# A change to a kernel

A Trainium2 kernel in raw Bass. Each change is traced through the code before it is run; then its result is given, and at the end why.

## The inputs

From the reference program:

~~~python
D_MODEL = 1024
BATCH = 1
SEQ = 512
DEPTH = 4
N_MIXERS = 3
N_ATTN_LAYERS = (DEPTH + 2) // 3
N_CONV_LAYERS = (DEPTH + 1) // 3
N_POOL_LAYERS = DEPTH // 3
N_HEADS = 8
HEAD_DIM = D_MODEL // N_HEADS // 2
ROT_DIM = HEAD_DIM // 4
ROPE_THETA = 500000.0
Q_BLOCK = 128
LAMBDA_STD = 0.1
CONV_WIDTH = 31
POOL_WINDOWS = (2, 4, 8, 16)
N_POOL_GROUPS = len(POOL_WINDOWS)
POOL_GROUP = D_MODEL // N_POOL_GROUPS
D_FF = int(math.ceil(8 * D_MODEL / 3 / 256) * 256)
ALPHA = float((2 * DEPTH) ** 0.25)
BETA = float((8 * DEPTH) ** -0.25)
LN_EPS = 1e-5
kernel_name = 'hybrid_diffattn_conformer_pool_deepnorm'
_drawn_inputs = setup_inputs
def setup_inputs(seed: int = 0) -> dict:
    key = jax.random.key(seed)
    ks = jax.random.split(key, 24)
    D = D_MODEL
    f32 = jnp.float32
    nrm = lambda k, shape, s: jax.random.normal(k, shape, f32) * s
    return {
        'x': nrm(ks[0], (BATCH, SEQ, D), 1.0),
        'attn_wqkv': nrm(ks[1], (N_ATTN_LAYERS, D, 3 * D), D ** -0.5),
        'attn_wo': nrm(ks[2], (N_ATTN_LAYERS, D, D), BETA * D ** -0.5),
        'attn_lambda': nrm(ks[3], (N_ATTN_LAYERS, 4, HEAD_DIM), LAMBDA_STD),
        'attn_subln_g': 1.0 + nrm(ks[4], (N_ATTN_LAYERS, 2 * HEAD_DIM), 0.02),
        'conv_pw1_w': nrm(ks[5], (N_CONV_LAYERS, D, 2 * D), D ** -0.5),
        'conv_pw1_b': nrm(ks[6], (N_CONV_LAYERS, 2 * D), 0.02),
        'conv_dw_w': nrm(ks[7], (N_CONV_LAYERS, CONV_WIDTH, D), CONV_WIDTH ** -0.5),
        'conv_dw_b': nrm(ks[8], (N_CONV_LAYERS, D), 0.02),
        'conv_ln_g': 1.0 + nrm(ks[9], (N_CONV_LAYERS, D), 0.02),
        'conv_ln_b': nrm(ks[10], (N_CONV_LAYERS, D), 0.02),
        'conv_pw2_w': nrm(ks[11], (N_CONV_LAYERS, D, D), BETA * D ** -0.5),
        'conv_pw2_b': nrm(ks[12], (N_CONV_LAYERS, D), 0.02),
        'pool_w': nrm(ks[13], (N_POOL_LAYERS, N_POOL_GROUPS, POOL_GROUP, POOL_GROUP), BETA * POOL_GROUP ** -0.5),
        'pool_b': nrm(ks[14], (N_POOL_LAYERS, D), 0.02),
        'pool_scale': 1.0 + nrm(ks[15], (N_POOL_LAYERS, D), 0.1),
        'ffn_w13': nrm(ks[16], (DEPTH, D, 2 * D_FF), D ** -0.5),
        'ffn_w2': nrm(ks[17], (DEPTH, D_FF, D), BETA * D_FF ** -0.5),
        'ln1_g': 1.0 + nrm(ks[18], (DEPTH, D), 0.02),
        'ln1_b': nrm(ks[19], (DEPTH, D), 0.02),
        'ln2_g': 1.0 + nrm(ks[20], (DEPTH, D), 0.02),
        'ln2_b': nrm(ks[21], (DEPTH, D), 0.02),
    }
def setup_inputs(seed=0):
    import zlib
    import numpy as np
    out = dict(_drawn_inputs(seed))
    spreads = {}
    factors = {'attn_lambda': 5.94,
     'attn_subln_g': 22.256,
     'conv_pw1_b': 8.0,
     'conv_dw_b': 8.0,
     'conv_ln_g': 24.937,
     'conv_ln_b': 23.495,
     'conv_pw2_b': 4.548,
     'pool_b': 4.57,
     'pool_scale': 3.584}
    for name, (base, spread) in spreads.items():
        noise = np.random.default_rng([zlib.crc32(name.encode()), seed]).standard_normal(out[name].shape)
        drawn = base * np.exp(spread * noise) if base else spread * noise
        out[name] = __import__('jax').numpy.asarray(drawn.astype(out[name].dtype))
    for name, factor in factors.items():
        out[name] = (out[name] * factor).astype(out[name].dtype)
    return out
~~~

## The kernel

This version passes the check below. Parts that the changes do not touch are left out, as marked.

~~~python
import math
from contextlib import ExitStack
import numpy as np
import concourse.bass as bass
from concourse import mybir
D, SEQ, DEPTH = 1024, 512, 4
P = 128
KD = D // P
TB = SEQ // P
BANK = 512
HEADS, HD = 8, 64
ROT = HD // 4
# ... lines 13 to 16 left out
FC = DFF // P
# ... lines 18 to 76 left out
    for before in range(u - RING, -1, -1):
# ... lines 78 to 80 left out
def form_order():
    order = []
    for p in range(SEVENS):
        if p == 0:
            order += [(p, f) for f in ("A11", "A12", "S2", "S1", "S3")]
        else:
            order += [(p, "A11"), (p - 1, "A22"), (p - 1, "S4"), (p, "A12"), (p, "S2"), (p, "S1"), (p, "S3")]
# ... lines 88 to 90 left out
G_A1, G_S1, G_S23, G_A22, G_S4 = range(5)
FORM_GROUP = {"A11": G_A1, "A12": G_A1, "S1": G_S1, "S2": G_S23, "S3": G_S23, "A22": G_A22, "S4": G_S4}
FORM_PLACE = {"A11": (0, 0), "A12": (0, 1), "S2": (1, 0), "S3": (1, 1), "A22": (2, 0), "S4": (2, 1), "S1": (3, 0)}
T3, T1, T2, T4 = range(4)
# ... lines 95 to 118 left out
def build(nc, x, wqkv, wo, lam, pw1, cln_g, cln_b, pw2, pw2_b, pool_w, pool_b, pool_s, w13, w2, g1, b1, g2, b2,
# ... lines 120 to 194 left out
    t_raw = hid[:, (FC - 8) * SEQ:FC * SEQ].rearrange("p (f k n) -> p f k n", f=4, k=4)
# ... lines 196 to 238 left out
    t_raw_done, t_sum_done, t_hi_done, t_lo_done = sem("t_raw_done"), sem("t_sum_done"), sem("t_hi_done"), sem("t_lo_done")
# ... lines 240 to 242 left out
    u2_done, u3_done, c22_done, c21_done, c12_done = (sem("u2_done"), sem("u3_done"), sem("c22_done"), sem("c21_done"),
                                                       sem("c12_done"))
# ... lines 245 to 287 left out
    def _(sp):
# ... lines 289 to 317 left out
        def load_up(i):
            u0 = unit0[i, "up"]
            for c in range(FC):
                for h in range(2):
                    u = u0 + 2 * c + h
                    src = by_columns(w13[i], h * DFF + c * P)
                    if SEVEN_FROM <= c - 2 < SEVEN_TO:
                        p = SEVENS * i + c - 2 - SEVEN_FROM
                        sp.wait_ge(form_lo[G_S4], p + 1)
                        sp.wait_ge(form_lo[G_S1], p + 1)
# ... lines 328 to 330 left out
        def load_down(i):
            u0 = unit0[i, "down"]
            sp.wait_ge(form_lo[G_S4], SEVENS * (i + 1) - 1)
            sp.wait_ge(form_lo[G_S1], SEVENS * (i + 1) - 1)
# ... lines 335 to 337 left out
            sp.wait_ge(form_lo[G_S1], SEVENS * (i + 1))
# ... lines 339 to 355 left out
        for i in range(DEPTH):
# ... lines 357 to 363 left out
            elif mixer == "convolution":
# ... lines 365 to 377 left out
    def _(pool):
# ... lines 379 to 386 left out
        for i in range(DEPTH):
            mixer = MIXER[i % 3]
            for half, (g, b) in enumerate(((g1, b1), (g2, b2))):
# ... lines 390 to 404 left out
                if half == 1:
                    pool.wait_ge(xT_hi_done, turned_before(n + 1))
                    pool.wait_ge(xT_lo_done, turned_before(n + 1))
                    for p in range(SEVENS):
# ... lines 409 to 414 left out
                        if m:
                            pool.wait_ge(form_lo[G_S23], m)
# ... lines 417 to 462 left out
    def _(act):
        def split_w(u, i=None, scale=RING):
            r = u % RING
            step = 0 if i is None else i * scale
            turns = 0 if i is None else i * (16 * (scale // RING))
            act.wait_ge(raw_loaded[r], turns + loaded(u))
            if slot_user_before(u) is not None:
                act.wait_ge(w_used, step + (slot_user_before(u) + 1))
            nc.scalar.activation(weight_hi(u), raw[:, r, :], ACT.Copy).then_inc(w_hi_done, 1)
        def split_a(src, slot):
            nc.scalar.activation(a_hi[:, slot, :], src, ACT.Copy).then_inc(a_hi_done, 1)
        def transposed(b, s):
            t = order_of(b - 1)[s]
            act.wait_ge(xT_ready, TB * b + s + 1)
            src = ps[:, 2 * t:2 * t + 2, :].rearrange("p b (k n) -> p (b k) n", n=P)
            if to_pooling(b):
                nc.scalar.activation(pT[:, :, t * P:(t + 1) * P], src, ACT.Copy).then_inc(pT_done, 1)
            else:
                nc.scalar.activation(xT_hi[:, :, t * P:(t + 1) * P], src, ACT.Copy).then_inc(xT_hi_done, 1)
        def up(i, stage, n, func, bias, beside=None):
            u0, g0, bank = unit0[i, stage], gated_before(i, stage), up_bank(i, stage)
            which = 0 if stage == "up" else 1
            last_done = (lambda: None)
            def pair(c, it=None):
                for k in range(1 if c == 0 else 0, 2):
                    split_w(u0 + 2 * c + LEAD + k, it)
                if beside and c:
                    beside(c - 1)
                step = 0 if it is None else it * RING
                act.wait_ge(w_used, step + (u0 + 2 * c + which + 1))
                if g0 + c >= 2:
                    act.wait_ge(gated, (0 if it is None else it * 2) + (g0 + c - 1))
                kind = dict(bias=bias(c)) if bias else {}
                nc.scalar.activation(gate[:, c % 2, :], ps[:, bank + 2 * (c % 2) + which, :], func, **kind).then_inc(gate_done, 1)
            def activated(c):
                act.wait_ge(w_used, u0 + 2 * c + which + 1)
                if g0 + c >= 2:
                    act.wait_ge(gated, g0 + c - 1)
                nc.scalar.activation(gate[:, c % 2, :], ps[:, bank + 2 * (c % 2) + which, :], func).then_inc(gate_done, 1)
            def turned_hi(r):
                act.wait_ge(t_sum_done, 4 * i + r + 1)
                nc.scalar.activation(t_hi[:, (T3, T1, T2, T4)[r], :, :], t_raw[:, (T3, T1, T2, T4)[r], :, :], ACT.Copy).then_inc(t_hi_done, 1)
            def form_high(p, g):
                m, (ug, uu) = SEVENS * i + p, seven_units(i, p)
                top, low = raw[:, ug % RING, :], raw[:, uu % RING, :]
                if g == G_A1:
                    act.wait_ge(raw_loaded[ug % RING], loaded(ug))
                    free, src, to = "A12", top, w_hi[:, seven_slot(i, 0), :]
                elif g == G_S1:
                    act.wait_ge(form_sum, 4 * m + 1)
                    free, src, to = "S1", low[:, 0:BANK], form(w_hi, i, "S1")
                elif g == G_S23:
                    act.wait_ge(form_sum, 4 * m + 3)
                    free, src, to = "S3", s23[:, :, :].rearrange("p h n -> p (h n)"), w_hi[:, seven_slot(i, 1), :]
                elif g == G_A22:
                    act.wait_ge(raw_loaded[uu % RING], loaded(uu))
                    free, src, to = "A22", low[:, BANK:2 * BANK], form(w_hi, i, "A22")
                else:
                    act.wait_ge(form_sum, 4 * m + 4)
                    free, src, to = "S4", top[:, BANK:2 * BANK], form(w_hi, i, "S4")
                if p:
                    act.wait_ge(form_used, used(i, p - 1, free))
                else:
                    act.wait_ge(w_used, u0 + 2 * SEVEN_FROM - RING + {"A12": 1, "S3": 2, "A22": 3, "S4": 3, "S1": 4}[free])
                nc.scalar.activation(to, src, ACT.Copy).then_inc(form_hi[g], 1)
            def keep_first(p):
                act.wait_ge(form_used, used(i, p, "A11"))
                if p == 0:
                    act.wait_ge(w_used, u0 + 2 * SEVEN_FROM)
                if p > 1:
                    act.wait_ge(c21_done, SEVENS * i + p - 1)
                nc.scalar.activation(sums_kept(i)[0][:, p % 2, :], ps[:, seven_bank(i), 0:HALF], ACT.Copy).then_inc(kept, 1)
            def first_tokens(p):
                c = SEVEN_FROM + p
                act.wait_ge(form_used, used(i, p, "A12"))
                act.wait_ge(gated, g0 + c - 1)
                nc.scalar.activation(gate[:, c % 2, 0:HALF], ps[:, seven_bank(i), 0:HALF], func).then_inc(head_done, 1)
            def last_tokens(p):
                c = SEVEN_FROM + p
                act.wait_ge(c12_done, SEVENS * i + p + 1)
                nc.scalar.activation(gate[:, c % 2, HALF:SEQ], gate[:, c % 2, HALF:SEQ], func).then_inc(gate_done, 1)
            if bias is None:
                split_w(u0 + AHEAD + 1)
                form_high(0, G_A1)
                activated(0)
                keep_first(0)
                form_high(0, G_S23)
                for r in range(4):
                    turned_hi(r)
                activated(1)
                form_high(0, G_S1)
                form_high(0, G_A22)
                form_high(0, G_S4)
                first_tokens(0)
                for p in range(1, SEVENS):
                    form_high(p, G_A1)
                    form_high(p, G_S1)
                    form_high(p, G_S23)
                    keep_first(p)
                    form_high(p, G_A22)
                    form_high(p, G_S4)
                    last_tokens(p - 1)
                    first_tokens(p)
                after, last = u0 + 2 * SEVEN_TO, SEVENS - 1
                act.wait_ge(form_used, used(i, last, "A12"))
                split_w(after)
                act.wait_ge(form_used, used(i, last, "S1"))
                act.wait_ge(gated, g0 + 1)
                split_a(hid[:, 0:SEQ], 0)
                act.wait_ge(form_used, used(i, last, "S3"))
                split_w(after + 1)
                act.wait_ge(gated, g0 + 2)
                split_a(hid[:, SEQ:2 * SEQ], 1)
                last_tokens(last)
                act.wait_ge(form_used, used(i, last, "S4"))
                act.wait_ge(gated, g0 + n)
            else:
                for c in range(n):
                    pair(c)
        def down(i, stage, n, base, arrived):
            u0 = unit0[i, stage]
            def chunk(c, it=None):
                arrived(c, it)
                if c >= RING:
                    act.wait_ge(w_used, (0 if it is None else it * RING) + (u0 + c - RING + 1))
                src = hid[:, base + c * SEQ:base + (c + 1) * SEQ] if it is None else \
                    hid[:, bass.ds(it * (RING * SEQ) + (base + c * SEQ), SEQ)]
                split_a(src, c % RING)
            body = n - TAIL - LEAD
            for c in range(body % RING):
                split_w(u0 + c + LEAD)
                chunk(c + LEAD)
            k = body % RING
            if body >= RING:
                with act.Fori(0, body // RING) as it:
                    for c in range(k, k + RING):
                        split_w(u0 + c + LEAD, it)
                        chunk(c + LEAD, it)
            for c in range(body, body + TAIL):
                split_w(u0 + c + LEAD)
                chunk(c + LEAD)
        def blocks(i, half):
            b = 2 * i + half + 1
            def squares(s):
                t = order_of(b - 1)[s]
                act.wait_ge(mean_ready, TB * (b - 1) + s + 1)
                nc.scalar.activation(ps[:, 2 * t:2 * t + 2, :], x_nat[:, t, :].rearrange("p (b n) -> p b n", b=2), ACT.Square,
                                     bias=neg_mean[:, s % 2:s % 2 + 1], accum_out=sq_sum[:, s % 2:s % 2 + 1]).then_inc(sq_done, 1)
            if b == 2 * DEPTH:
                for s in range(TB):
                    squares(s)
                return
            if to_pooling(b):
                act.wait_ge(a_lo_done, chunks_before(i, "down") + FC)
            elif half or MIXER[i % 3] != "pooling":
                for k in range(AHEAD):
                    split_w(next_unit(i, half) + k)
            squares(0)
            for s in range(TB):
                if s < TB - 1:
                    squares(s + 1)
                if s == TB - 1 and to_pooling(b):
                    for k in range(AHEAD):
                        split_w(next_unit(i, half) + k)
                elif s == TB - 1:
                    split_w(next_unit(i, half) + AHEAD)
                transposed(b, s)
        transposed(0, 0)
        split_w(0)
        transposed(0, 1)
        for k in range(1, AHEAD + 1):
            split_w(k)
        transposed(0, 2)
        transposed(0, 3)
        heads = 0
        for i in range(DEPTH):
# ... lines 639 to 744 left out
            elif mixer == "convolution":
# ... lines 746 to 784 left out
    def _(dve):
# ... lines 786 to 816 left out
        def normalise(i, half, s, last_unit, onward):
# ... lines 818 to 822 left out
            elif mixer == "pooling":
# ... lines 824 to 922 left out
        for i in range(DEPTH):
# ... lines 924 to 1040 left out
            elif mixer == "convolution":
# ... lines 1042 to 1069 left out
                x_at, y_at = 0, 0
                for c in range(KD):
                    for k in range(1 if c == 0 else 0, 2):
                        split_w(u0 + 2 * c + LEAD + k)
                    if c == 1:
                        dve.wait_ge(gated, g0 + 1)
                        for m in range(ALONE):
                            tap(0, m)
                        x_at = ALONE
                    if c == KD - 1:
                        glued(c)
                    if c >= 2:
                        dve.wait_ge(gated, g0 + c)
                        for m in range(PACE):
                            tap(1, y_at + m)
                            tap(0, x_at + m)
                        x_at, y_at = x_at + PACE, y_at + PACE
                    if c < KD - 1:
                        glued(c)
                dve.wait_ge(gated, g0 + KD)
                while y_at < totals[1]:
                    tap(1, y_at)
                    y_at += 1
                    if x_at < totals[0]:
                        tap(0, x_at)
                        x_at += 1
                def centred(s, t):
                    dve.wait_ge(conv_ready, s + 1)
                    for h in range(2):
                        st = nc.vector.bn_stats(stats[:, s % 2, h, :], ps[:, 2 * t + h, :])
                    link(st)
                    link(nc.vector.bn_aggr(mean_var[:, s % 2, :], stats[:, s % 2, :, :].rearrange("p h n -> p (h n)")))
                    nc.vector.tensor_scalar(var_eps[:, s % 2:s % 2 + 1], mean_var[:, s % 2, 1:2], EPS, None, ALU.add).then_inc(cvar_done, 1)
                    if s == 0:
                        dve.wait_ge(mix_loaded, 48)
                    nc.vector.scalar_tensor_tensor(z_nat(t), ps[:, 2 * t:2 * t + 2, :].rearrange("p b n -> p (b n)"),
                                                   mean_var[:, s % 2, 0:1], cln_g_rows, ALU.subtract, ALU.mult).then_inc(ccentred, 1)
                def scaled(s, t):
                    dve.wait_ge(crstd_done, s + 1)
                    dve.wait_ge(ccentred, s + 1)
                    nc.vector.scalar_tensor_tensor(z_nat(t), z_nat(t), rstd[:, s % 2:s % 2 + 1], cln_b_rows,
                                                   ALU.mult, ALU.add).then_inc(cnormed, 1)
                def back_lo(s, t):
                    dve.wait_ge(chi_done, s + 1)
                    src = ps[:, 2 * t:2 * t + 2, :].rearrange("p b (k n) -> p (b k) n", n=P)
                    at = slice(t * P, (t + 1) * P)
                    nc.vector.tensor_tensor(xT_lo[:, :, at], src, xT_hi[:, :, at].bitcast(f32), ALU.subtract).then_inc(clo_done, 1)
                w0 = unit0[i, "pw2"]
                for s, t in enumerate(ORDER):
                    centred(s, t)
                    scaled(s, t)
                    if s:
                        back_lo(s - 1, ORDER[s - 1])
                    if s == 1:
                        for c in range(LEAD, RING):
                            split_w(w0 + c)
                back_lo(TB - 1, ORDER[TB - 1])
                for c in range(RING, KD):
                    split_w(w0 + c)
                blocks(i, 0, unit0[i, "pw2"] + KD - 1)
            else:
                blocks(i, 0, None)
            u0, g0 = unit0[i, "up"], gated_before(i, "up")
            bank = up_bank(i, "up")
            def pair(c, it=None):
                for k in range(1 if c == 0 else 0, 2):
                    split_w(u0 + 2 * c + LEAD + k, it)
                dve.wait_ge(gate_done, (0 if it is None else it * 2) + (g0 + c + 1))
                dve.wait_ge(w_used, (0 if it is None else it * RING) + (u0 + 2 * c + 2))
                dst = hid[:, c * SEQ:(c + 1) * SEQ] if it is None else hid[:, bass.ds(it * (2 * SEQ) + c * SEQ, SEQ)]
                nc.vector.tensor_tensor(dst, gate[:, c % 2, :], ps[:, bank + 2 * (c % 2) + 1, :], ALU.mult).then_inc(gated, 1)
            def gating(c):
                dve.wait_ge(gate_done, g0 + c + 1)
                dve.wait_ge(w_used, u0 + 2 * c + 2)
                nc.vector.tensor_tensor(hid[:, c * SEQ:(c + 1) * SEQ], gate[:, c % 2, :], ps[:, bank + 2 * (c % 2) + 1, :], ALU.mult).then_inc(gated, 1)
            def tokens_whole():
                turns = turned_before(2 * i + 2)
                dve.wait_ge(xT_hi_done, turns)
                dve.wait_ge(xT_lo_done, turns)
                for r, (k0, at) in enumerate(((4, HALF), (0, HALF), (0, 0), (4, 0))):
# ... lines 1150 to 1162 stand in the diff
            def turned_lo(r):
                dve.wait_ge(t_hi_done, 4 * i + r + 1)
                nc.vector.tensor_tensor(t_lo[:, LOW_PLACE[r], :, :], t_raw[:, r, :, :], t_hi[:, r, :, :].bitcast(f32), ALU.subtract).then_inc(t_lo_done, 1)
            def form_low(p, g):
                m, (ug, uu) = SEVENS * i + p, seven_units(i, p)
                top, low = raw[:, ug % RING, :], raw[:, uu % RING, :]
                dve.wait_ge(form_hi[g], m + 1)
                if g == G_A1:
                    src, hi, to = top, w_hi[:, seven_slot(i, 0), :], w_lo[:, seven_slot(i, 0), :]
                elif g == G_S23:
                    src, hi, to = s23[:, :, :].rearrange("p h n -> p (h n)"), w_hi[:, seven_slot(i, 1), :], w_lo[:, seven_slot(i, 1), :]
                else:
                    f = {G_S1: "S1", G_A22: "A22", G_S4: "S4"}[g]
                    src = {G_S1: low[:, 0:BANK], G_A22: low[:, BANK:2 * BANK], G_S4: top[:, BANK:2 * BANK]}[g]
                    hi, to = form(w_hi, i, f), form(w_lo, i, f)
                nc.vector.tensor_tensor(to, src, hi.bitcast(f32), ALU.subtract).then_inc(form_lo[g], 1)
            X, Y, Z = seven_bank(i), seven_bank(i) + 1, seven_bank(i) + 2
            firsts, (u2, u3) = sums_kept(i)[0], (sums_kept(i)[1][:, h, :] for h in range(2))
            def make_u2(p):
                dve.wait_ge(kept, SEVENS * i + p + 1)
                dve.wait_ge(form_used, used(i, p, "S2"))
                nc.vector.tensor_tensor(u2, firsts[:, p % 2, :], ps[:, Y, 0:HALF], ALU.add).then_inc(u2_done, 1)
            def make_u3_c22(p):
                c = SEVEN_FROM + p
                dve.wait_ge(form_used, used(i, p, "S3"))
                nc.vector.tensor_tensor(u3, firsts[:, p % 2, :], ps[:, Y, 0:HALF], ALU.add).then_inc(u3_done, 1)
                dve.wait_ge(u3_done, SEVENS * i + p + 1)
                nc.vector.tensor_tensor(hid[:, c * SEQ + HALF:(c + 1) * SEQ], u3, ps[:, Z, 0:HALF], ALU.add).then_inc(c22_done, 1)
            def make_c21(p):
                c = SEVEN_FROM + p
                dve.wait_ge(form_used, used(i, p, "A22"))
                nc.vector.tensor_tensor(hid[:, c * SEQ:c * SEQ + HALF], firsts[:, p % 2, :], ps[:, Y, 0:HALF], ALU.add).then_inc(c21_done, 1)
            def make_c12(p):
                c = SEVEN_FROM + p
                dve.wait_ge(form_used, used(i, p, "S4"))
                dve.wait_ge(u2_done, SEVENS * i + p + 1)
                nc.vector.tensor_tensor(gate[:, c % 2, HALF:SEQ], u2, ps[:, Z, 0:HALF], ALU.add).then_inc(c12_done, 1)
            def gating_seven(p):
                c = SEVEN_FROM + p
                dve.wait_ge(gate_done, g0 + c + 1)
                dve.wait_ge(c21_done, SEVENS * i + p + 1)
                dve.wait_ge(c22_done, SEVENS * i + p + 1)
                both = hid[:, c * SEQ:(c + 1) * SEQ]
                nc.vector.tensor_tensor(both, gate[:, c % 2, :], both, ALU.mult).then_inc(gated, 1)
            split_w(u0 + AHEAD + 1)
            tokens_whole()
# ... lines 1209 to 1223 stand in the diff
                form_low(p, G_S1)
                form_low(p, G_S23)
                make_c21(p - 1)
                form_low(p, G_A22)
                make_c12(p - 1)
                form_low(p, G_S4)
                gating_seven(p - 1)
                make_u2(p)
            after, last = u0 + 2 * SEVEN_TO, SEVENS - 1
            split_w(after)
            split_a(hid[:, 0:SEQ], 0, chunks_before(i, "down") + 1)
            make_u3_c22(last)
            split_w(after + 1)
            if to_pooling(2 * i + 2):
                dve.wait_ge(form_lo[G_S23], SEVENS * (i + 1))
                nc.vector.memset(zeros[:, :], 0.0).then_inc(zeroed, 1)
            make_c21(last)
            split_a(hid[:, SEQ:2 * SEQ], 1, chunks_before(i, "down") + 2)
            make_c12(last)
            gating_seven(last)
            down(i, "down", FC, 0)
            blocks(i, 1, unit0[i, "down"] + FC - 1)
    @block.tensor
    def _(pe):
        def exact(dst, lhs, rhs, start, stop, check=False):
            nc.tensor.matmul(dst, lhs[0], rhs[0], start=start, stop=False, skip_group_check=check)
            nc.tensor.matmul(dst, lhs[0], rhs[1], start=False, stop=False, skip_group_check=check)
            return nc.tensor.matmul(dst, lhs[1], rhs[0], start=False, stop=stop, skip_group_check=check)
        def split_ready(u, it=None):
            step = 0 if it is None else it * RING
            pe.wait_ge(w_hi_done, step + (u + 1))
            pe.wait_ge(w_lo_done, step + (u + 1))
        def up_unit(u, bank, it=None, part=None):
            if not part:
                split_ready(u, it)
            ks = range(KD) if part is None else range(part * KD // 4, (part + 1) * KD // 4)
            for k in ks:
                w = [x[:, k * P:(k + 1) * P] for x in (weight_hi(u), weight_lo(u))]
                m = exact(ps[:, bank, :], w, (xT_hi[:, k, :], xT_lo[:, k, :]), k == 0, k == KD - 1)
            if part in (None, 3):
                m.then_inc(w_used, 1)
        def up_columns(u, bank, at):
            split_ready(u)
            for k in range(KD):
                w = [x[:, k * P:(k + 1) * P] for x in (weight_hi(u), weight_lo(u))]
                m = exact(ps[:, bank, at], w, (xT_hi[:, k, at], xT_lo[:, k, at]), k == 0, k == KD - 1)
            return m
        def up(i, stage, n, first_down=None):
            u0, g0, bank = unit0[i, stage], gated_before(i, stage), up_bank(i, stage)
            b = 2 * i + (stage == "up")
            def pair(c, it=None):
                if g0 + c >= 2:
                    pe.wait_ge(gated, (0 if it is None else it * 2) + (g0 + c - 1))
                for s in range(2):
                    up_unit(u0 + 2 * c + s, bank + 2 * (c % 2) + s, it)
            turned(b)
            for k in range(AHEAD + 1):
                up_columns(u0 + k, bank + k, second_half(b)).then_inc(w_used, 1)
            X, Y, Z = seven_bank(i), seven_bank(i) + 1, seven_bank(i) + 2
            def tokens(f, k):
                if f in ("A11", "A12", "S4"):
                    k0, at = {"A11": (0, 0), "A12": (4, 0), "S4": (4, HALF)}[f]
                    return xT_hi[:, k0 + k, at:at + HALF], xT_lo[:, k0 + k, at:at + HALF]
                r = {"A22": T4, "S1": T1, "S2": T2, "S3": T3}[f]
                return t_hi[:, r, k, :], t_lo[:, LOW_PLACE[r], k, :]
            def product(p, f):
                m, g = SEVENS * i + p, FORM_GROUP[f]
                pe.wait_ge(form_hi[g], m + 1)
                pe.wait_ge(form_lo[g], m + 1)
                if f == "A11" and p:
                    pe.wait_ge(head_done, m)
# ... lines 1295 to 1306 stand in the diff
                    pe.wait_ge(u3_done, m + 1)
                elif f == "S4":
                    pe.wait_ge(c22_done, m + 1)
                dst = ps[:, {"A11": X, "A12": X, "S1": Z, "S4": Z}.get(f, Y), 0:HALF]
                hi, lo = form(w_hi, i, f), form(w_lo, i, f)
                for k in range(4):
                    at = slice(k * P, (k + 1) * P)
                    x_hi, x_lo = tokens(f, k)
                    ms = [nc.tensor.matmul(dst, hi[:, at], x_hi, start=k == 0 and f in ("A11", "S1", "S2"), stop=False, skip_group_check=True),
                          nc.tensor.matmul(dst, hi[:, at], x_lo, start=False, stop=False, skip_group_check=True),
                          nc.tensor.matmul(dst, lo[:, at], x_hi, start=False, stop=k == 3, skip_group_check=True)]
                    if k == 0 and (p, f) == (SEVENS - 1, "A11"):
                        for m, done in zip(ms, (w_hi_done, w_lo_done, w_used)):
                            m.then_inc(done, 2 * SEVENS)
                ms[-1].then_inc(form_used, 1)
            if stage == "up":
                order = form_order()
                product(*order[0])
                up_unit(u0 + AHEAD + 1, bank + AHEAD + 1)
                for p, f in order[1:-2]:
                    product(p, f)
                first_down(0)
                for p, f in order[-2:]:
                    product(p, f)
                first_down(1)
            else:
                up_unit(u0 + AHEAD + 1, bank + AHEAD + 1)
                for c in range(2, n):
                    pair(c)
        def down_block(acts, u, t, start, stop, half=None):
            lhs = [a[:, t * P:(t + 1) * P] for a in acts]
            for h in range(2):
                m = exact(ps[:, 2 * t + h, :], lhs, [w[:, h * BANK:(h + 1) * BANK] for w in (weight_hi(u), weight_lo(u))], start, stop)
            return m
        def chunk_ready(n, it=None):
            step = 0 if it is None else it * RING
            pe.wait_ge(a_hi_done, step + n)
            pe.wait_ge(a_lo_done, step + n)
        def turn(b, s):
            t = order_of(b - 1)[s]
            if b:
                pe.wait_ge(x_new, TB * (b - 1) + s + 1)
            else:
                pe.wait_ge(x_loaded[t], 16)
            for k in range(KD):
                m = nc.tensor.transpose(ps[:, 2 * t + k // 4, (k % 4) * P:(k % 4 + 1) * P], x_nat[:, t, k * P:(k + 1) * P], ident)
            m.then_inc(xT_ready, 1)
        def pool_turn(b, t):
            pe.wait_ge(x_new, TB * (b - 1) + t + 1)
            for h in range(2):
                for k in range(4):
                    c = 4 * h + k
                    g = c // (KD // GROUPS)
                    lo = g * P if t else B_FIRST + g * P
                    m = nc.tensor.matmul(ps[:, 2 * t + h, k * P:(k + 1) * P], x_nat[:, t, c * P:(c + 1) * P], band[:, lo:lo + P],
                                         start=k == 0, stop=k == 3 and t == 0)
                for k in range(4 if t else 0):
                    c = 4 * h + k
                    g = c // (KD // GROUPS)
                    m = nc.tensor.matmul(ps[:, 2 * t + h, k * P:k * P + EDGE], x_nat[:, t - 1, c * P:(c + 1) * P],
                                         band_edge[:, g * EDGE:(g + 1) * EDGE], start=False, stop=k == 3)
            m.then_inc(xT_ready, 1)
        def turned(b):
            pe.wait_ge(xT_hi_done, turned_before(b + 1))
            pe.wait_ge(xT_lo_done, turned_before(b + 1))
        def v_block(u0, c, t):
            return down_block((xT_hi[:, c, :], xT_lo[:, c, :]), u0 + c, t, c == 0, c == KD - 1)
        def ahead(b, k):
            i, stage = b // 2, "up" if b % 2 else UNITS[MIXER[b // 2 % 3]][0][0]
            u0 = unit0[i, stage]
            if stage == "v":
                split_ready(u0 + k)
                for s, t in enumerate(order_of(b - 1)[:2]):
                    if k == 0:
                        pe.wait_ge(xT_hi_done, turned_before(b) + s + 1)
                        pe.wait_ge(xT_lo_done, turned_before(b) + s + 1)
                    v_block(u0, k, t)
            else:
                if k == 0:
                    pe.wait_ge(xT_hi_done, turned_before(b) + 2)
# ... lines 1387 to 1394 left out
        def down(i, stage, n):
# ... lines 1396 to 1404 left out
            def second_down():
                pe.wait_ge(head_done, SEVENS * (i + 1))
                pe.wait_ge(c21_done, SEVENS * (i + 1))
                pe.wait_ge(c12_done, SEVENS * (i + 1))
# ... lines 1409 to 1424 left out
        def down_end(i, stage, n):
# ... lines 1426 to 1432 left out
            for s, t in enumerate(order_of(b - 1)):
# ... lines 1434 to 1455 left out
                elif s in (1, 2) and b < 2 * DEPTH:
# ... lines 1457 to 1470 left out
        for i in range(DEPTH):
            mixer = MIXER[i % 3]
            if mixer == "attention":
# ... lines 1474 to 1524 left out
                def values(j, c, it):
# ... lines 1526 to 1528 left out
                    elif c == 0 and j == HEADS - 1:
                        pe.wait_ge(oT_done, H0 + HEADS - 2)
                    elif c == 0 and H0 + j:
# ... lines 1532 to 1644 left out
            elif mixer == "convolution":
# ... lines 1646 to 1817 left out
~~~

## The check

Each version is built for the chip and then run in the instruction-level simulator with its race detector on. The run must end, and the outputs must be finite and agree with the reference within bounds. A version can fail by a data race, a semaphore race, a deadlock, NaN or inf, wrong values, a read of memory that it has not written, or a refusal by the build. The simulator fills memory that was never written with NaN and refuses most reads of bytes that still belong to an earlier tile.

## Change 1, to the kernel above

~~~diff
--- before.py
+++ after.py
@@ -1150,13 +1150,15 @@
                     nc.vector.tensor_tensor(t_raw[:, r, :, :], xT_hi[:, k0:k0 + 4, at:at + HALF].bitcast(f32),
                                             xT_lo[:, k0:k0 + 4, at:at + HALF].bitcast(f32), ALU.add).then_inc(t_raw_done, 1)
             def token_sums():
-                r22, r12, r11, r21 = (t_raw[:, r, :, :] for r in range(4))
+                r22, r12, r11 = (t_raw[:, r, :, :] for r in range(3))
                 dve.wait_ge(t_raw_done, 4 * i + 2)
                 nc.vector.tensor_tensor(r22, r22, r12, ALU.subtract).then_inc(t_sum_done, 1)
                 dve.wait_ge(t_raw_done, 4 * i + 3)
                 nc.vector.tensor_tensor(r12, r12, r11, ALU.subtract).then_inc(t_sum_done, 1)
                 dve.wait_ge(t_sum_done, 4 * i + 2)
                 nc.vector.tensor_tensor(r11, r22, r11, ALU.add).then_inc(t_sum_done, 1)
+            def last_sum():
+                r11, r21 = (t_raw[:, r, :, :] for r in (2, 3))
                 dve.wait_ge(t_raw_done, 4 * i + 4)
                 dve.wait_ge(t_sum_done, 4 * i + 3)
                 nc.vector.tensor_tensor(r21, r21, r11, ALU.subtract).then_inc(t_sum_done, 1)
@@ -1209,15 +1211,17 @@
             form_low(0, G_A1)
             token_sums()
             form_low(0, G_S23)
+            turned_lo(T2)
+            turned_lo(T1)
+            form_low(0, G_S1)
             gating(0)
-            for r in range(3):
-                turned_lo(r)
-            form_low(0, G_S1)
+            turned_lo(T3)
+            make_u2(0)
+            last_sum()
             gating(1)
-            turned_lo(3)
             form_low(0, G_A22)
             form_low(0, G_S4)
-            make_u2(0)
+            turned_lo(T4)
             for p in range(1, SEVENS):
                 form_low(p, G_A1)
                 make_u3_c22(p - 1)
@@ -1295,12 +1299,15 @@
                 elif f == "A12":
                     pe.wait_ge(kept, m + 1)
                 elif f == "S2":
-                    pe.wait_ge(t_lo_done, 4 * i + 3)
+                    pe.wait_ge(t_lo_done, 4 * i + 1)
                     if p:
                         pe.wait_ge(c21_done, m)
-                elif f == "S1" and p:
-                    pe.wait_ge(c12_done, m)
+                elif f == "S1":
+                    pe.wait_ge(t_lo_done, 4 * i + 2)
+                    if p:
+                        pe.wait_ge(c12_done, m)
                 elif f == "S3":
+                    pe.wait_ge(t_lo_done, 4 * i + 3)
                     pe.wait_ge(u2_done, m + 1)
                 elif f == "A22":
                     pe.wait_ge(t_lo_done, 4 * (i + 1))
~~~

### Trace

1. The hunks in order.
 - `token_sums` loses its fourth subtraction, which becomes `last_sum`. It touches `t_raw` slots 2 and 3, `t_raw_done` and `t_sum_done`.
 - The VectorE prologue of the Strassen-like phase is reordered: `turned_lo(T2)`, `turned_lo(T1)`, `form_low(0, G_S1)`, `gating(0)`, `turned_lo(T3)`, `make_u2(0)`, `last_sum()`, `gating(1)`, `form_low(0, G_A22)`, `form_low(0, G_S4)`, `turned_lo(T4)`. It touches `t_lo`, `t_lo_done`, `gated`, `u2_done` and `form_lo`.
 - TensorE's `product` changes its `t_lo_done` thresholds: S2 waits for 4i+1, S1 for 4i+2, S3 for 4i+3. A22 keeps 4(i+1).
 - ScalarE's block is not in the diff.

2. Operands and names. `T3, T1, T2, T4 = range(4)` gives T3=0, T1=1, T2=2, T4=3. `tokens_whole` fills slot 0 with (4, HALF), slot 1 with (0, HALF), slot 2 with (0, 0) and slot 3 with (4, 0). The new unpacking `for r in range(3)` names slots 0, 1, 2 as r22, r12, r11. `(2, 3)` names r11 and r21 as before. Shapes and engines are unchanged, and every name exists.

3. Do the new `t_lo_done` thresholds match the new order of increments? VectorE increments for T2, T1, T3, T4. After the first, at 4i+1, slot T2 is ready, and S2 reads T2 through `"S2": T2`. After the second T1 is ready, and S1 reads T1. After the third T3 is ready, and S3 reads T3. A22 reads T4 and waits for all four. All increments come from VectorE in its queue order, which the Trainium skill's TensorE page gives as strict FIFO for this engine. The thresholds are consistent. `LOW_PLACE` stands in lines left out, so its slot sharing is not judged.

4. Does `turned_lo` in the order 2, 1, 0 read slots of `t_hi` that are filled? `turned_lo(r)` waits `t_hi_done, 4 * i + r + 1`. ScalarE's loop `for r in range(4): turned_hi(r)` fills slots 0, 1, 2, 3 in order. For r=2 the wait is for 4i+3, so slots 0 to 2 are filled; for r=1 and r=0 the waits are met already. Reading is covered.

5. What does ScalarE need for those fills? `turned_hi(r)` has `act.wait_ge(t_sum_done, 4 * i + r + 1)`. At i=0 the waits are for 1, 2, 3 and 4. The shortened `token_sums` issues three increments, so `t_sum_done` is 3 when it ends. The first three `turned_hi` calls pass, and `turned_lo(T2)` and `turned_lo(T1)` on VectorE pass behind them. The fourth, `turned_hi(3)`, needs 4.

6. Where does the fourth increment now come from? In the printed lines only `last_sum` gives it: `nc.vector.tensor_tensor(r21, r21, r11, ALU.subtract).then_inc(t_sum_done, 1)`. On VectorE it stands after `form_low(0, G_S1)`, `gating(0)`, `turned_lo(T3)` and `make_u2(0)`. Can VectorE pass all of these while ScalarE stands at `turned_hi(3)`?

7. The first is `form_low(0, G_S1)`, with `dve.wait_ge(form_hi[g], m + 1)`. At i=0, p=0, m=0 it needs `form_hi[G_S1]` at 1. The increment is in ScalarE's `form_high`: `nc.scalar.activation(to, src, ACT.Copy).then_inc(form_hi[g], 1)`. ScalarE's order for p=0 is:
 - `form_high(0, G_A1)`, `activated(0)`, `keep_first(0)`, `form_high(0, G_S23)`;
 - `for r in range(4): turned_hi(r)`;
 - `activated(1)`, then `form_high(0, G_S1)`.
 So `form_high(0, G_S1)` stands behind `turned_hi(3)` in ScalarE's program.

8. The values at the stop, for i=0: `t_sum_done` = 3, `t_hi_done` = 3, `form_hi[G_S1]` = 0. ScalarE waits for `t_sum_done` >= 4. VectorE waits for `form_hi[G_S1]` >= 1. Each engine has its own instruction stream, and the wait stands in it ahead of the later instruction. ScalarE cannot reach `form_high(0, G_S1)`, and VectorE cannot reach `last_sum`. The cycle is closed by these two engines alone.

9. Could another increment free it? `form_hi[G_S1]` is raised on the printed lines only by `form_high(p, G_S1)`, and the p ≥ 1 calls come later on ScalarE. The first up stage, at i=0, has no earlier layer from which a surplus could stem; the values are cumulative with 4 sums and `SEVENS` forms per layer. TensorE and GpSimd only wait on these or feed `form_sum`, which `form_high` needs as well. The old order placed the whole of `token_sums`, with four increments, ahead of the first `turned_lo` and of `form_low(0, G_S1)`, so ScalarE's loop could run out; the split removed that.

10. The rest, briefly. `gating(0)` needs `gate_done` from `activated(0)`, which precedes the turned loop on ScalarE, so that call alone would pass. `make_u2(0)` needs `kept` from `keep_first(0)`, also earlier, and `form_used` for S2, whose forms and `t_lo` slot come before it. `gating(1)` needs `gate_done` from `activated(1)`, behind `turned_hi(3)`, and stands after `last_sum`, so it adds no second cycle. S3 waits `u2_done`, and `make_u2(0)` would precede it.

11. Is there an earlier fault of another kind? `last_sum` writes slot 3 and reads slot 2 after waits on `t_raw_done` 4i+4 and `t_sum_done` 4i+3. `turned_hi(2)` only reads slot 2. The three sums in `token_sums` keep their waits: `t_sum_done` 4i+2 still stands before r11 is rewritten. Up to the stop, what these sums read is ordered after its writes by these waits, and no unwritten bytes appear.

12. Weighing. Thresholds and slots agree, and the tile math is unchanged. The cycle between `turned_hi(3)` on ScalarE and `form_low(0, G_S1)` on VectorE depends on no timing and arises in the first layer's up stage. The forecast is that the run stops there and does not end.

Verdict before the run: it deadlocks (chance of passing: 3 in 100).

### Result

The version deadlocked.

~~~text
DeadlockException: Deadlock detected!
simulate(): machine quiescent with 10 timeline(s) still parked — deadlock:
  Core 0: ACT waits for DVE, DVE waits for ACT.
  The program has branches, so an instruction said to be still to come may never run.
  Core 0: ACT is stuck at I-2662 (Activation, kernel.py:504): t_sum_done (Sem178) is 3 and must be >= 4. DVE I-6336 (TensorTensor, kernel.py:1164) would add 1, but comes 7 instructions after I-6325, where DVE is stuck; 12 more instructions would add to it.
  Core 0: DVE is stuck at I-6325 (TensorTensor, kernel.py:1180): form_hi1 (Sem186) is 0 and must be >= 1. ACT I-2667 (Activation, kernel.py:527) would add 1, but comes 3 instructions after I-2662, where ACT is stuck; 79 more instructions would add to it.
  Core 0: PE is stuck at I-11801 (EventSemaphore, just before kernel.py:1322): form_hi1 (Sem186) is 0 and must be >= 1. ACT I-2667 (Activation, kernel.py:527) would add 1, but comes 3 instructions after I-2662, where ACT is stuck; 79 more instructions would add to it.
  Core 0: SP is stuck at I-225 (EventSemaphore, just before kernel.py:328): form_lo4 (Sem194) is 0 and must be >= 1. DVE I-6343 (TensorTensor, kernel.py:1180) would ad
~~~

## Trying a fix

Steps 5 to 8 found this fault. ACT's stop at line 504, with `t_sum_done` 3 of 4, is `turned_hi(3)`; DVE's at line 1180, with `form_hi1` 0 of 1, is `form_low(0, G_S1)`. `last_sum` must precede that call.

~~~diff
--- before.py
+++ after.py
@@ -1214,9 +1214,9 @@
             turned_lo(T2)
             turned_lo(T1)
+            last_sum()
             form_low(0, G_S1)
             gating(0)
             turned_lo(T3)
             make_u2(0)
-            last_sum()
             gating(1)
             form_low(0, G_A22)
~~~

`last_sum` waits only on increments VectorE has already issued, so `turned_hi(3)` gets its fourth count and ScalarE reaches `form_high(0, G_S1)`. The T2, T1, T3, T4 order and TensorE's thresholds stay. `make_u2(0)` needs only `kept` and product S2, both reachable. What remains is a second fault in memory shared by left-out layouts, since `make_u2(0)` still precedes `turned_lo(T4)`; that looks unlikely. Chance of passing: 86 in 100.

The patched version passed the check.

The run confirms that the patch cures the fault; it does not prove the left-out layouts, and the patched version was not run on a chip. The claim that `last_sum` "must precede that call" is too strong: issuing `turned_hi(3)` after `form_high(0, G_S1)` on ScalarE would break this cycle too. The patch gives up part of the change: the fourth sum no longer waits behind `form_low(0, G_S1)`, `gating(0)`, `turned_lo(T3)` and `make_u2(0)`.

## Why change 1 failed

The deciding rule comes from the code: an increment placed behind a wait on its own engine cannot free another engine if the increment which that wait needs comes after the other engine's own blocked wait. Before the change, `token_sums` gave all four increments ahead of the first wait for a form that ScalarE makes after its turned loop. A chip would hang as well, since no schedule meets the waits. On a chip: not run.

The trace in hindsight. The forecast of a deadlock was right, and steps 5 to 8 decided it.

Step 9 goes beyond the printed lines where it says "TensorE and GpSimd only wait on these or feed `form_sum`": the printed GpSimd lines wait on `form_lo[G_S23]`, not on `t_sum_done` or `form_hi`, and no printed line raises `form_sum`. The cycle stands without it. Step 1 is false where it says `token_sums` loses its "fourth subtraction": the four operations are three subtractions and one `ALU.add`, and the one moved is the fourth operation and the third subtraction.

Step 3 left the slot sharing of `LOW_PLACE` unjudged, so step 11's finding on what these sums read does not cover `t_lo`. The deadlock did not settle that doubt. The patched version keeps the T2, T1, T3, T4 order and the new thresholds, and its pass shows no clash there under the check. The trace named no second fault, and none showed once the cycle was gone.

To carry over. When an increment is moved later on one engine, list the waits now ahead of it there and check that none of the increments they need comes, directly or through other engines, after the consuming engine's own wait for the moved one.
